# Final RMS norm and output store: per-token column totals, early gain multiply, broadcast factor in PSUM, stores in five parts

A Trainium2 kernel in raw Bass, reviewed for correctness before it was run.

## The reference

~~~python
import jax, jax.numpy as jnp
from jax import lax
import numpy as np
D_MODEL = 1024
BATCH = 1
SEQ = 256
DEPTH = 2
DEC_BATCH = 8
DEC_SEQ = 8
PAST_LEN = 256
PAGE_SIZE = 128
N_A_LAYERS = DEPTH // 2
N_B_LAYERS = DEPTH - N_A_LAYERS
A_HEADS = 8
A_DV = D_MODEL // A_HEADS
A_DK = A_DV // 2
A_HK = A_HEADS * A_DK
A_HV = A_HEADS * A_DV
A_PROJ = 2 * A_HK + 2 * A_HV + 2 * A_HEADS
MLSTM_CHUNK = 64
B_HEADS = 8
B_HD = D_MODEL // B_HEADS
B_HW = B_HEADS * B_HD
MOBA_BLOCK = 256
MOBA_TOPK = 3
PROMPT_Q_BLOCK = 16
D_FF = 2816
EPS = 1e-6
kernel_name = "yoco_mlstm_moba_macaron_step"
F32 = jnp.float32
def rmsnorm(x, g):
    xf = x.astype(F32)
    y = xf * lax.rsqrt(jnp.mean(xf * xf, axis=-1, keepdims=True) + EPS)
    return (y * g.astype(F32)).astype(x.dtype)
def swiglu(h, w_in, w_out):
    gu = h @ w_in
    g, u = jnp.split(gu, 2, axis=-1)
    return (jax.nn.silu(g) * u) @ w_out
def alibi_slopes():
    return 2.0 ** (-8.0 * jnp.arange(1, B_HEADS + 1, dtype=F32) / B_HEADS)
def mlstm_cell(q, k, v, logi, logf, c0, n0, m0, chunk):
    bt, t, nh, _ = q.shape
    dv = v.shape[-1]
    nc = t // chunk
    def to_chunks(a):
        return a.astype(F32).reshape(bt, nc, chunk, nh, -1).transpose(1, 0, 3, 2, 4)
    def gate_chunks(a):
        return a.astype(F32).reshape(bt, nc, chunk, nh).transpose(1, 0, 3, 2)
    causal = jnp.tril(jnp.ones((chunk, chunk), dtype=bool))
    def step(carry, inp):
        c, n, m = carry
        qc, kc, vc, li, lf = inp
        b = jnp.cumsum(lf, axis=-1)
        d = jnp.where(causal, b[..., :, None] - b[..., None, :] + li[..., None, :], -jnp.inf)
        inter = b + m[..., None]
        m_loc = jnp.maximum(inter, jnp.max(d, axis=-1))
        w_intra = jnp.exp(d - m_loc[..., None])
        w_inter = jnp.exp(inter - m_loc)
        sw = jnp.einsum('bhtd,bhsd->bhts', qc, kc) * w_intra
        num = w_inter[..., None] * jnp.einsum('bhtd,bhde->bhte', qc, c) + jnp.einsum('bhts,bhse->bhte', sw, vc)
        qn = w_inter * jnp.einsum('bhtd,bhd->bht', qc, n) + jnp.sum(sw, axis=-1)
        den = jnp.maximum(jnp.abs(qn), jnp.exp(-m_loc))
        hc = num / den[..., None]
        b_last = b[..., -1]
        g = b_last[..., None] - b + li
        m_new = jnp.maximum(b_last + m, jnp.max(g, axis=-1))
        a = jnp.exp(b_last + m - m_new)
        w = jnp.exp(g - m_new[..., None])
        c_new = a[..., None, None] * c + jnp.einsum('bhs,bhsd,bhse->bhde', w, kc, vc)
        n_new = a[..., None] * n + jnp.einsum('bhs,bhsd->bhd', w, kc)
        return (c_new, n_new, m_new), hc
    xs = (to_chunks(q), to_chunks(k), to_chunks(v), gate_chunks(logi), gate_chunks(logf))
    (c, n, m), hs = lax.scan(step, (c0.astype(F32), n0.astype(F32), m0.astype(F32)), xs)
    h = hs.transpose(1, 0, 3, 2, 4).reshape(bt, t, nh, dv)
    return h, c, n, m
def mlstm_mixer(h, w_in, b_gate, g_head, w_out, c0, n0, m0, chunk):
    bt, t, _ = h.shape
    proj = h @ w_in
    q, k, v, o, gates = jnp.split(proj, [A_HK, 2 * A_HK, 2 * A_HK + A_HV, 2 * A_HK + 2 * A_HV], axis=-1)
    q = q.reshape(bt, t, A_HEADS, A_DK)
    k = k.reshape(bt, t, A_HEADS, A_DK) * (A_DK ** -0.5)
    v = v.reshape(bt, t, A_HEADS, A_DV)
    gates = gates.astype(F32) + b_gate.astype(F32)
    logi = gates[..., :A_HEADS]
    logf = jax.nn.log_sigmoid(gates[..., A_HEADS:])
    hc, c, n, m = mlstm_cell(q, k, v, logi, logf, c0, n0, m0, chunk)
    hn = hc * lax.rsqrt(jnp.mean(hc * hc, axis=-1, keepdims=True) + EPS)
    hn = hn.reshape(bt, t, A_HV) * g_head.astype(F32)
    out = (jax.nn.sigmoid(o.astype(F32)) * hn).astype(h.dtype) @ w_out
    return out, c, n, m
def moba_attention(q, k, v, q_pos, q_block):
    bt, tq, nh, hd = q.shape
    tk = k.shape[1]
    nb = -(-tk // MOBA_BLOCK)
    pad = nb * MOBA_BLOCK - tk
    kb = jnp.pad(k, ((0, 0), (0, pad), (0, 0), (0, 0))).reshape(bt, nb, MOBA_BLOCK, nh, hd)
    vb = jnp.pad(v, ((0, 0), (0, pad), (0, 0), (0, 0))).reshape(bt, nb, MOBA_BLOCK, nh, hd)
    k_mean = jnp.mean(kb.astype(F32), axis=2)
    n_sel = min(MOBA_TOPK, nb)
    slopes = alibi_slopes()
    scale = hd ** -0.5
    b_idx = jnp.arange(bt)[:, None, None, None]
    h_idx = jnp.arange(nh)[None, None, :, None]
    blk_off = jnp.arange(MOBA_BLOCK, dtype=jnp.int32)
    nq = tq // q_block
    qs = q.reshape(bt, nq, q_block, nh, hd).transpose(1, 0, 2, 3, 4)
    ps = q_pos.reshape(nq, q_block)
    def attend(args):
        qc, pc = args
        own = pc // MOBA_BLOCK
        qf = qc.astype(F32)
        gate = jnp.einsum('bqhd,bnhd->bqhn', qf, k_mean)
        past = jnp.arange(nb)[None, :] < own[:, None]
        gate = jnp.where(past[None, :, None, :], gate, -jnp.inf)
        top_val, top_idx = lax.top_k(gate, n_sel)
        own_b = jnp.broadcast_to(own[None, :, None, None], (bt, q_block, nh, 1)).astype(top_idx.dtype)
        idx = jnp.concatenate([top_idx, own_b], axis=-1)
        ok = jnp.concatenate([jnp.isfinite(top_val), jnp.ones((bt, q_block, nh, 1), dtype=bool)], axis=-1)
        kg = kb[b_idx, idx, :, h_idx]
        vg = vb[b_idx, idx, :, h_idx]
        key_pos = idx[..., None] * MOBA_BLOCK + blk_off
        dist = pc[None, :, None, None, None] - key_pos
        s = jnp.einsum('bqhd,bqhnkd->bqhnk', qf, kg.astype(F32)) * scale
        s = s - slopes[None, None, :, None, None] * dist.astype(F32)
        s = jnp.where(ok[..., None] & (dist >= 0), s, -jnp.inf)
        p = jax.nn.softmax(s.reshape(bt, q_block, nh, -1), axis=-1).reshape(s.shape)
        out = jnp.einsum('bqhnk,bqhnkd->bqhd', p, vg.astype(F32))
        return out.astype(q.dtype)
    out = lax.map(attend, (qs, ps))
    return out.transpose(1, 0, 2, 3, 4).reshape(bt, tq, nh, hd)
def trunk(x, c_in, n_in, m_in, k_past, v_past, q_pos, chunk, q_block,
          g_norm, w_ffn_in, w_ffn_out, w_in_a, b_gate_a, g_head_a, w_out_a,
          g_kv, w_kv, w_q_b, w_out_b, g_final):
    bt, t, _ = x.shape
    cs, ns, ms = [], [], []
    k_new = v_new = k_all = v_all = None
    for l in range(DEPTH):
        x = x + 0.5 * swiglu(rmsnorm(x, g_norm[l, 0]), w_ffn_in[l, 0], w_ffn_out[l, 0])
        h = rmsnorm(x, g_norm[l, 1])
        if l < N_A_LAYERS:
            out, c, n, m = mlstm_mixer(h, w_in_a[l], b_gate_a[l], g_head_a[l], w_out_a[l],
                                       c_in[l], n_in[l], m_in[l], chunk)
            cs.append(c); ns.append(n); ms.append(m)
        else:
            j = l - N_A_LAYERS
            q = (h @ w_q_b[j]).reshape(bt, t, B_HEADS, B_HD)
            att = moba_attention(q, k_all, v_all, q_pos, q_block)
            out = att.reshape(bt, t, B_HW) @ w_out_b[j]
        x = x + out
        x = x + 0.5 * swiglu(rmsnorm(x, g_norm[l, 2]), w_ffn_in[l, 1], w_ffn_out[l, 1])
        if l == N_A_LAYERS - 1:
            kv = rmsnorm(x, g_kv) @ w_kv
            k_new, v_new = jnp.split(kv, 2, axis=-1)
            k_new = k_new.reshape(bt, t, B_HEADS, B_HD)
            v_new = v_new.reshape(bt, t, B_HEADS, B_HD)
            if k_past is None:
                k_all, v_all = k_new, v_new
            else:
                k_all = jnp.concatenate([k_past.astype(k_new.dtype), k_new], axis=1)
                v_all = jnp.concatenate([v_past.astype(v_new.dtype), v_new], axis=1)
    y = rmsnorm(x, g_final)
    return y, jnp.stack(cs), jnp.stack(ns), jnp.stack(ms), k_new, v_new
def setup_inputs(seed: int = 0) -> dict:
    key = jax.random.key(seed)
    ks = jax.random.split(key, 24)
    n_pages = PAST_LEN // PAGE_SIZE
    n_pool = (DEC_BATCH * n_pages * 5) // 4
    nrm = jax.random.normal
    x_prompt = nrm(ks[0], (BATCH, SEQ, D_MODEL), F32)
    x_sample = nrm(ks[1], (DEC_BATCH, DEC_SEQ, D_MODEL), F32)
    state_c = 0.1 * nrm(ks[2], (N_A_LAYERS, DEC_BATCH, A_HEADS, A_DK, A_DV), F32)
    state_n = 0.1 * nrm(ks[3], (N_A_LAYERS, DEC_BATCH, A_HEADS, A_DK), F32)
    state_m = 0.5 * nrm(ks[4], (N_A_LAYERS, DEC_BATCH, A_HEADS), F32)
    cache_k = nrm(ks[5], (n_pool, PAGE_SIZE, B_HEADS, B_HD), F32)
    cache_v = nrm(ks[6], (n_pool, PAGE_SIZE, B_HEADS, B_HD), F32)
    page_table = jax.random.permutation(ks[7], n_pool)[:DEC_BATCH * n_pages].reshape(DEC_BATCH, n_pages).astype(jnp.int32)
    g_norm = 1.0 + 0.02 * nrm(ks[8], (DEPTH, 3, D_MODEL), F32)
    w_ffn_in = nrm(ks[9], (DEPTH, 2, D_MODEL, 2 * D_FF), F32) * D_MODEL ** -0.5
    w_ffn_out = nrm(ks[10], (DEPTH, 2, D_FF, D_MODEL), F32) * D_FF ** -0.5
    w_in_a = nrm(ks[11], (N_A_LAYERS, D_MODEL, A_PROJ), F32) * D_MODEL ** -0.5
    b_gate_a = jnp.concatenate([0.1 * nrm(ks[12], (N_A_LAYERS, A_HEADS), F32),
                                3.0 + 0.1 * nrm(ks[13], (N_A_LAYERS, A_HEADS), F32)], axis=-1)
    g_head_a = 1.0 + 0.02 * nrm(ks[14], (N_A_LAYERS, A_HV), F32)
    w_out_a = nrm(ks[15], (N_A_LAYERS, A_HV, D_MODEL), F32) * A_HV ** -0.5
    g_kv = 1.0 + 0.02 * nrm(ks[16], (D_MODEL,), F32)
    w_kv = nrm(ks[17], (D_MODEL, 2 * B_HW), F32) * D_MODEL ** -0.5
    w_q_b = nrm(ks[18], (N_B_LAYERS, D_MODEL, B_HW), F32) * D_MODEL ** -0.5
    w_out_b = nrm(ks[19], (N_B_LAYERS, B_HW, D_MODEL), F32) * B_HW ** -0.5
    g_final = 1.0 + 0.02 * nrm(ks[20], (D_MODEL,), F32)
    return {"x_prompt": x_prompt, "x_sample": x_sample, "state_c": state_c, "state_n": state_n,
            "state_m": state_m, "cache_k": cache_k, "cache_v": cache_v, "page_table": page_table,
            "g_norm": g_norm, "w_ffn_in": w_ffn_in, "w_ffn_out": w_ffn_out, "w_in_a": w_in_a,
            "b_gate_a": b_gate_a, "g_head_a": g_head_a, "w_out_a": w_out_a, "g_kv": g_kv,
            "w_kv": w_kv, "w_q_b": w_q_b, "w_out_b": w_out_b, "g_final": g_final}
def reference(x_prompt, x_sample, state_c, state_n, state_m, cache_k, cache_v, page_table,
              g_norm, w_ffn_in, w_ffn_out, w_in_a, b_gate_a, g_head_a, w_out_a,
              g_kv, w_kv, w_q_b, w_out_b, g_final):
    weights = (g_norm, w_ffn_in, w_ffn_out, w_in_a, b_gate_a, g_head_a, w_out_a,
               g_kv, w_kv, w_q_b, w_out_b, g_final)
    bp, tp, _ = x_prompt.shape
    bs, ts, _ = x_sample.shape
    c0 = jnp.zeros((N_A_LAYERS, bp, A_HEADS, A_DK, A_DV), F32)
    n0 = jnp.zeros((N_A_LAYERS, bp, A_HEADS, A_DK), F32)
    m0 = jnp.zeros((N_A_LAYERS, bp, A_HEADS), F32)
    pos_p = jnp.arange(tp, dtype=jnp.int32)
    y_prompt, c_prompt, n_prompt, m_prompt, k_prompt, v_prompt = trunk(
        x_prompt, c0, n0, m0, None, None, pos_p, min(MLSTM_CHUNK, tp), PROMPT_Q_BLOCK, *weights)
    past_len = page_table.shape[1] * cache_k.shape[1]
    k_past = cache_k[page_table].reshape(bs, past_len, B_HEADS, B_HD)
    v_past = cache_v[page_table].reshape(bs, past_len, B_HEADS, B_HD)
    pos_s = past_len + jnp.arange(ts, dtype=jnp.int32)
    y_sample, c_sample, n_sample, m_sample, k_sample, v_sample = trunk(
        x_sample, state_c, state_n, state_m, k_past, v_past, pos_s, ts, 1, *weights)
    return (y_prompt, y_sample, c_prompt, n_prompt, m_prompt, k_prompt, v_prompt,
            c_sample, n_sample, m_sample, k_sample, v_sample)
_drawn_inputs = setup_inputs
def setup_inputs(seed=0):
    import zlib
    import numpy as np
    out = dict(_drawn_inputs(seed))
    spreads = {}
    factors = {'g_head_a': 5.491, 'g_kv': 8.074, 'g_final': 8.649}
    for name, (base, spread) in spreads.items():
        noise = np.random.default_rng([zlib.crc32(name.encode()), seed]).standard_normal(out[name].shape)
        drawn = base * np.exp(spread * noise) if base else spread * noise
        out[name] = __import__('jax').numpy.asarray(drawn.astype(out[name].dtype))
    for name, factor in factors.items():
        out[name] = (out[name] * factor).astype(out[name].dtype)
    return out
~~~

## The kernel before

This version passed the check below.

Parts that the change does not touch are left out, as marked.

~~~python
from contextlib import ExitStack
import concourse.bass as bass
from concourse import mybir
D = 1024
KT = D // 128
TP, NB, TS = 256, 8, 8
NS = NB * TS
T = TP + NS
FF = 2816
FK = FF // 128
HALF = FK // 2
H = 8
DK, DV = 64, 128
HP = H // 2
PAST, PAGE = 256, 128
NPG = PAST // PAGE
EPS = 1e-6
BIG = 3e38
PAIR = 2 * KT * 128
OUTU = HALF * 128
RAW = 4
QKV_UNITS, O_UNITS = 8, 4
C_ID, C_ONE, C_CAP, C_ND, C_NDS, C_BM, C_SL, C_B4 = 0, 128, 256, 704, 1088, 1376, 1384, 1392
C_COLS = 1396
QB, SLOT, RB = 4, 32, 160
R_HALF, R_MUL, R_NEG, R_DEL, R_M0 = 0, 256, 576, 896, 904
R_COLS = 1224
P_G, P_HEAD, P_BI, P_BF = 0, 64, 72, 73
P_COLS = 74
# ... lines 30 to 39 left out
def trunk_program(nc, w_in, w_out, w_a, w_oa, w_kv, w_q, w_ob, w_gate, x_in, par_in, con_in, row_in,
# ... lines 41 to 43 left out
    ALU, ACT, AX = mybir.AluOpType, mybir.ActivationFunctionType, mybir.AxisListType
    SLOPE = slopes()
    ctx = ExitStack()
    with ctx:
        def sb(name, shape, dt=f32, where=ctx):
            return where.enter_context(nc.sbuf_tensor(name, shape, dt))
        def sem(name):
            return ctx.enter_context(nc.semaphore(name))
# ... lines 52 to 126 left out
        bank = [ctx.enter_context(nc.psum_tensor(f"bank{i}", [128, 512], f32)) for i in range(8)]
# ... lines 128 to 139 left out
        kv_used = sem("cache_unit_used")
        CACHE, EARLY = 2 * NB, 2
        early_loaded = [sem(f"early_key_unit_loaded{i}") for i in range(EARLY)]
        pair_free = sem("pair_banks_evacuated")
        gate_ready = sem("gate_scaled")
        silu_ready = sem("silu_done")
        hid_ready = sem("hidden_done")
        hid_hi = sem("hidden_hi_done")
        hid_lo = sem("hidden_lo_done")
        x_ready = sem("x_chunk_ready")
        hh_done = sem("h_hi_done")
        hl_done = sem("h_lo_done")
        sq_done = sem("squares_done")
        sum_done = sem("square_sum_done")
        ssq_done = sem("square_total_done")
        root_done = sem("root_done")
        rms_done = sem("rms_done")
        s_dve = sem("vector_steps")
        s_act = sem("scalar_steps")
        s_out = sem("outputs_stored")
        s_y = sem("y_stored")
        y_done = sem("y_chunk_done")
        mo_done = sem("last_m_gathered")
        spread_set = sem("spread_zeros_set")
        cp_out_s = sem("prompt_state_stored")
        gates_mm = sem("gates_multiplied")
        wgg_done = sem("gate_weights_scaled")
        abs_done = sem("gate_abs_done")
        ln_done = sem("gate_log_done")
        dm_done = sem("m0_minus_m_done")
        mt_done = sem("m_rows_done")
        aw_done = sem("key_weight_rows_done")
        rows_a = sem("rows_by_vector_done")
        rows_b = sem("rows_by_scalar_done")
        rows_t = sem("rows_transposed")
        cols_done = sem("columns_done")
        ac_done = sem("carry_factors_done")
        acb_mm = sem("carry_factors_spread")
        o_even = sem("output_gate_even_chunk_multiplied")
        o_kept = sem("output_gate_chunk_kept")
        tanh_done = sem("output_gate_tanh_done")
        half_gain = sem("head_gains_halved")
        hs_done = sem("sample_parts_gathered")
# ... lines 183 to 236 left out
        FFN_UNITS = FK + 2 * KT
        U_FFN = [0, 0, 0, 0]
        at = 0
        U_FFN[0] = at; at += FFN_UNITS
        U_A = at; at += QKV_UNITS + O_UNITS
        U_OA = at; at += 4
        U_FFN[1] = at; at += FFN_UNITS
        U_KV = at; at += 8
        U_FFN[2] = at; at += FFN_UNITS
        U_Q = at; at += 4
        U_OB = at; at += 4
        U_FFN[3] = at; at += FFN_UNITS
        U_END = at
        RING_CACHE = CACHE - EARLY
        ORDER = (0, 2, 1, 3)
        V_BANKS = [[bank[i][:, :] for i in b] for b in ((4, 5, 6), (0, 1, 4), (4, 5, 6), (2, 3, 7))]
        V_LAST = (U_A + 3, U_A + 5, U_KV + 5, U_KV + 7)
        P_A = FK
        P_OA = P_A + 4
        P_KV = P_OA + FK
        P_Q = P_KV + 4 + FK
        P_OB = P_Q + 4
        P_FFN = [0, P_OA, P_KV + 4, P_OB]
        HALVES = {1: ((10, 0),), 2: ((10, 1),), 3: ((11, 0),), 4: ((11, 1),), 5: ((12, 0),), 6: ((12, 1),),
                  7: ((13, 0), (13, 1))}
        XB = [0, 2 * KT, 3 * KT, 5 * KT]
        block = ctx.enter_context(nc.Block())
        def cached_at(r):
            return r - U_OB - 1 + EARLY if U_OB < r <= U_OB + RING_CACHE else None
        def unit_at(r):
            return r if r <= U_OB else r - RING_CACHE
        def loads_after(r):
            return sum(16 if cached_at(q) is None else 16 * NPG for q in range(r % RAW, r + 1, RAW))
        def raw_of(n):
            return n if n <= U_OB else n + RING_CACHE
        def raw_of_cache(c):
            return U_OB + 1 + c - EARLY
        def width(n):
            return OUTU if any(f + FK <= n < f + FFN_UNITS for f in U_FFN) else PAIR
        @block.sync
        def _(sp):
            def slot_free(r):
                before = r - RAW
                if before >= 0 and cached_at(before) is None:
                    sp.wait_ge(lo_done, unit_at(before) + 1)
                elif before >= 0:
                    sp.wait_ge(kv_used, cached_at(before) + 1)
            def load(r, src, w):
                slot_free(r)
                sp.dma_start(raw[:, r % RAW, 0:w], src).then_inc(loaded[r % RAW], 16)
            def ffn(f):
                base = raw_of(U_FFN[f])
                for k in range(RAW):
                    load(base + k, w_in[f, k], PAIR)
                    if f == 0 and k == 0:
                        for m in range(KT):
                            sp.dma_start(x[:, m, :], x_in[:, m, :]).then_inc(s_x[m], 16)
                    if f == 0 and k == 1:
                        sp.dma_start(con[:, :], con_in).then_inc(s_con, 16)
                        sp.dma_start(row[:, :], row_in).then_inc(s_con, 16)
                        sp.dma_start(wg[:, :, :], w_gate).then_inc(s_con, 16)
                        sp.dma_start(pages[:, :], pt_in).then_inc(s_pg, 16)
                with sp.Fori(0, (FK - RAW) // RAW) as i:
                    for j in range(RAW):
                        sp.wait_ge(lo_done, i * RAW + (U_FFN[f] + j + 1))
                        sp.dma_start(raw[:, (base + j) % RAW, 0:PAIR],
                                     w_in[f, bass.ds(i * RAW + (RAW + j), 1)].rearrange("a p c -> p (a c)")
# ... lines 304 to 306 left out
                for k in range(2 * KT):
                    load(base + FK + k, w_out[f, k], OUTU)
            sp.dma_start(par[:, :], par_in).then_inc(s_par, 16)
            ffn(0)
            for k in range(QKV_UNITS + O_UNITS):
# ... lines 312 to 320 left out
            load(U_OB, w_ob[0], PAIR)
            sp.wait_ge(s_pg, 16)
            def page_of(c, j):
                at = NPG * (c % NB) + j
                page = sp.value_load(pages[0:1, at:at + 1], min_val=0, max_val=kc_in.shape[0] - 1)
                return (kc_in if c < NB else vc_in)[bass.ds(page, 1), :, :].rearrange("a p c -> p (a c)")
            def load_cache(c):
                r = raw_of_cache(c)
                slot_free(r)
                for j in range(NPG):
                    sp.dma_start(raw[:, r % RAW, j * 1024:j * 1024 + 1024], page_of(c, j)
                                 ).then_inc(loaded[r % RAW], 16)
            sp.wait_ge(unit_done, U_Q)
            def load_early(c, j):
                sp.dma_start(early_keys[c][j], page_of(c, j)).then_inc(early_loaded[c], 16)
            load_early(0, 0)
            load_early(0, 1)
            load_early(1, 0)
            load_cache(EARLY)
            sp.wait_ge(rms_done, 5)
            load_early(1, 1)
            for c in range(EARLY + 1, CACHE):
                load_cache(c)
            for k in range(1, 4):
                load(raw_of(U_OB + k), w_ob[k], PAIR)
            ffn(3)
            for m in range(KT):
                sp.wait_ge(y_done, m + 1)
                sp.dma_start(y_out[:, m, :], x[:, m, :]).then_inc(s_y, 16)
            sp.wait_ge(s_y, 16 * KT)
            sp.wait_ge(cn_out, 16 * H)
            sp.wait_ge(cp_out_s, 16 * H // 2)
            sp.wait_ge(s_out, 16 * 3)
        @block.tensor
        def _(pe):
            def passes(out, wh, wl, mh, ml, first, last):
                pe.matmul(out, wh, mh, start=first, stop=False)
                pe.matmul(out, wh, ml, start=False, stop=False)
                return pe.matmul(out, wl, mh, start=False, stop=last)
            def chunk(out, s, c):
                for kt in range(KT):
                    mm = chunk_part(out, s, c, kt)
                return mm
            def chunk_part(out, s, c, kt):
                w = (c * KT + kt) * 128
                return passes(out, w_hi[:, s, w:w + 128], w_lo[:, s, w:w + 128],
                              h_hi[:, kt, :], h_lo[:, kt, :], kt == 0, kt == KT - 1)
            def split_at_kt(count):
                return lambda kt: pe.wait_ge(hl_done, count + kt + 1)
            def pair_unit(n, p, n_at, p_at, h_wait=None, between=None, added=None, last_of_h=False):
                pe.wait_ge(lo_done, n + 1)
                if added:
                    pe.wait_ge(x_ready, added)
                elif p_at >= 2:
                    pe.wait_ge(pair_free, p - 1)
                b = 2 * (p_at % 2)
                if h_wait is None and not last_of_h:
                    chunk(bank[b][:, 0:T], n_at % 2, 0)
                    chunk(bank[b + 1][:, 0:T], n_at % 2, 1).then_inc(unit_done, 1)
# ... lines 380 to 393 left out
            def units_to_x(u, p, xbase, first, end, h_wait=None):
                for k in range(first, end):
                    pair_unit(u + k, p + k, u + k, p + k, h_wait if k == 0 else None,
                              added=xbase + 2 * k - 2 if k >= 2 else None, last_of_h=(k == end - 1))
            def total(j):
                pe.wait_ge(sum_done, KT * (j + 1))
                if j == 0:
                    pe.wait_ge(s_con, 48)
                else:
                    pe.wait_ge(root_done, j)
                if j in (1, 3):
                    token_totals()
                pe.matmul(bank[6][:, 0:T], ones, sqsum[:, :], start=True, stop=True).then_inc(ssq_done, 1)
            def ffn(f, h_wait, between, behind=None, values=0):
                u, p = U_FFN[f], P_FFN[f]
# ... lines 409 to 416 left out
                def out_chunk(m, m_at, wait_hidden):
                    out = bank[4 + m_at % 2][:, 0:T]
                    if m_at >= 2:
                        pe.wait_ge(x_ready, m + (XB[f] - 1))
                    for part in range(2):
                        pe.wait_ge(lo_done, m * 2 + (u + FK + part + 1))
# ... lines 423 to 446 left out
            def value_tile(s, kt, t, out):
# ... lines 448 to 456 left out
                return pe.matmul(out, hs[:, kt, :], wl, start=False, stop=last)
            def value_unit(n, half, outs, last_of_h=False, sample_wait=None):
                pe.wait_ge(lo_done, n + 1)
                ks = range(4 * half, 4 * half + 4)
# ... lines 461 to 549 left out
            def head_outputs(h):
                W = DV + 1
# ... lines 552 to 667 left out
            def prompt_outputs(h):
# ... lines 669 to 672 left out
                pe.matmul(bank[7][:, 128:256], v_tok[:, 1, h, 0:DV], pt[:, h % 2, 256:384],
                          start=False, stop=True).then_inc(pr_o, 1)
            def new_scores(r):
                for k in range(QB):
# ... lines 677 to 701 left out
            def turn_probs(i):
# ... lines 703 to 706 left out
                w = SLOT * (r % 2) + SLOT
                pe.transpose(bank[r][0:w, 256:384], ss[:, r, PAST + SLOT - w:PAST + SLOT], ident).then_inc(sm_t, 1)
            def cache_outputs(b):
                raw_at, q = raw_of_cache(NB + b), b // 4
# ... lines 711 to 736 left out
            def turn_late_outputs(g):
# ... lines 738 to 740 left out
                else:
                    pe.wait_ge(sm_lo, 1)
                    pe.wait_ge(sm_od, 1)
                pe.transpose(bank[5 - g][:, 0:128], o_rows[:, 2 * g + 1, :], ident).then_inc(sm_ot, 1)
            pe.wait_ge(pair_free, P_Q + 3)
            pe.wait_ge(x_ready, 4 * KT)
            prompt_scores(0)
            pe.wait_ge(pair_free, P_Q + 4)
# ... lines 749 to 761 left out
                if h + 1 < H:
                    cache_unit(2 * h + 2)
                    if h in (2, 4):
                        turn_probs(h - 1)
                prompt_turn(h)
                if h + 1 < H:
                    prompt_scores(h + 1)
                    cache_unit(2 * h + 3)
                    prompt_outputs(h)
                    if h in (1, 3):
                        turn_probs(h - 1)
                    if h == 5:
                        turn_early_outputs()
            turn_late_outputs(0)
            turn_late_outputs(1)
            prompt_outputs(H - 1)
            def attended_at_kt(kt):
                pe.wait_ge(pr_lo, kt + 1)
                pe.wait_ge(sm_lo, kt // 4 + 2)
            units_to_x(U_OB, P_OB, 4 * KT, 0, 4, attended_at_kt)
            ffn(3, split_at_kt(7 * KT), None, lambda: total(5))
            total(6)
        @block.scalar
        def _(sc):
            chain = Chain(sc, s_act)
            def split(n, n_at, r_val):
                for part in range(2):
                    split_half(n, n_at, r_val, part)
            def split_half(n, n_at, r_val, part):
                w = width(n_at) // 2
                if part == 0:
                    sc.wait_ge(loaded[raw_of(n_at) % RAW], r_val)
                    if n_at >= 2:
                        sc.wait_ge(unit_done, n - 1)
                sc.activation(w_hi[:, n_at % 2, part * w:part * w + w],
                              raw[:, raw_of(n_at) % RAW, part * w:part * w + w], ACT.Copy).then_inc(hi_done, 1)
            def split_at(n):
                if n < U_END:
                    split(n, n, loads_after(raw_of(n)))
            def update(j, m, norm, xr):
                sc.wait_ge(*xr)
                if norm is not None:
                    h_split(m, norm)
                square(j, m)
            def square(j, m):
                c = KT * j + m
                if c >= 2:
                    sc.wait_ge(sum_done, c - 1)
                sc.activation(sq[:, m % 2, :], x[:, m, :], ACT.Square).then_inc(sq_done, 1)
            def h_split(m, norm):
                sc.activation(h_hi[:, m, :], x[:, m, :], ACT.Copy,
                              scale=par[:, P_G + KT * norm + m:P_G + KT * norm + m + 1]).then_inc(hh_done, 1)
            def root_of(j):
                sc.wait_ge(ssq_done, j + 1)
                if j >= 1:
                    sc.wait_ge(rms_done, j)
                sc.activation(root[:, :], bank[6][:, 0:T], ACT.Sqrt, bias=epsc[:, 0:1], scale=1.0 / D
                              ).then_inc(root_done, 1)
                if j in (1, 3):
                    sc.activation(rcol[:, :], bank[6][:, 320:323], ACT.Sqrt, bias=epsc[:, 0:1], scale=1.0 / D
                                  ).then_inc(rcol_root, 1)
            def hidden(f, k, k_at):
                c = k + FK * f
                sc.wait_ge(gate_ready, c + 1)
                sc.activation(act[:, k_at % 2, :], gate[:, k_at % 2, :], ACT.Silu).then_inc(silu_ready, 1)
                sc.wait_ge(hid_ready, c + 1)
                dst = f_hi[:, k, :] if isinstance(k, int) else \
                    f_hi[:, bass.ds(k, 1), :].rearrange("p a t -> p (a t)")
                sc.activation(dst, up[:, k_at % 2, :], ACT.Copy).then_inc(hid_hi, 1)
            def ffn(f, j_out, norm, post, xbase):
                u = U_FFN[f]
                post()
                with sc.Fori(0, (FK - 2) // 4) as i:
                    for j in range(1, 5):
                        n = u + j + 1
                        split(i * 4 + n, n, i * 16 + loads_after(raw_of(n)))
                        hidden(f, i * 4 + (j - 1), j - 1)
                split_at(u + FK)
                hidden(f, FK - 2, FK - 2)
                split_at(u + FK + 1)
                hidden(f, FK - 1, FK - 1)
                split_at(u + FK + 2)
                for m in range(1, KT):
                    split_at(u + FK + 2 * m + 1)
                    update(j_out, m - 1, norm, (x_ready, xbase + m))
                    split_at(u + FK + 2 * m + 2)
            split_at(0)
            sc.wait_ge(s_par, 16)
            for m in range(KT):
                update(0, m, N_A0, (s_x[m], 16))
            sc.wait_ge(s_set, 4)
            def first_post():
                split_at(1)
                root_of(0)
                sc.wait_ge(s_con, 48)
                sc.wait_ge(sel_set, 1)
                for i in range(2):
                    sc.activation(sel[32 * i:32 * i + 8, :, :],
                                  ident[0:8, 0:8].unsqueeze(2).to_broadcast([8, H, 128]), ACT.Copy).then_inc(sel_done, 1)
            ffn(0, 1, N_A1, first_post, 0)
            def gather_samples(count):
                sc.wait_ge(hl_done, count)
                for i, part in enumerate((h_hi, h_lo)):
                    sc.activation(hs[:, :, 64 * i:64 * i + 64], part[:, :, TP:T].bitcast(f32), ACT.Copy
                                  ).then_inc(hs_done, 1)
            def keep_prompt_values(i):
                sc.wait_ge(rcol_done, i // 2 + 1)
                for t in range(2):
                    sc.wait_ge(v_mm, 2 * i + t + 1)
                    sc.activation(v_tok[:, t, 4 * (i % 2):4 * (i % 2) + 4, 0:DV],
                                  V_BANKS[i][t].rearrange("p (h d) -> p h d", h=4), ACT.Copy,
                                  scale=rcol[:, t:t + 1]).then_inc(v_kept, 1)
            def lower_sample_values(i):
                sc.wait_ge(unit_done, V_LAST[i] + 1)
                if i >= 1:
                    sc.wait_ge(v_sum, i)
                sc.activation(v_part, V_BANKS[i][2][64:128, :], ACT.Copy, scale=rcol[64:128, 2:3]).then_inc(v_half, 1)
            def tanh(c):
                sc.wait_ge(o_kept, c + 1)
                sc.activation(og[:, c, :], og[:, c, :], ACT.Tanh, scale=0.5).then_inc(tanh_done, 1)
            split_at(U_A + 1)
            update(1, KT - 1, N_A1, (x_ready, KT))
# ... lines 884 to 887 left out
            chain.link(sc.activation(fa[:, :], fa[:, :], ACT.Exp, scale=-1.0))
            sc.activation(fa[:, :], fa[:, :], ACT.Ln, bias=1.0).then_inc(ln_done, 1)
            split_at(U_A + 3)
            split_at(U_A + 4)
# ... lines 892 to 894 left out
            sc.wait_ge(mt_done, 1)
            sc.activation(rows[96:104, 0:T], mt[:, :], ACT.Exp, scale=-1.0).then_inc(rows_b, 1)
            sc.wait_ge(aw_done, 2)
            sc.activation(rows[32:40, 0:T], g40[0:8, :], ACT.Exp).then_inc(rows_b, 1)
            sc.wait_ge(rows_b, 1)
            sc.activation(neg_hl[0:8, :], neg[:, :], ACT.Copy).then_inc(neg_hi, 1)
            keep_prompt_values(0)
            split_at(U_A + 5)
# ... lines 903 to 910 left out
            sc.activation(cols[0:NS, 2, 0:96], bank[6][0:NS, 256:352], ACT.Copy)
            sc.activation(cols[:, 2, 96:104], bank[6][:, 384:392], ACT.Copy).then_inc(cols_done, 1)
            sc.wait_ge(acb_mm, 1)
            sc.activation(acb[:, :, :], bank[7][:, 0:32].rearrange("p (a h) -> p a h", a=4), ACT.Copy
                          ).then_inc(cols_done, 1)
            split_at(U_A + 8)
            def decay(h):
                sc.wait_ge(d_done, h + 1)
                sc.wait_ge(qm_done, 2 * h + 2)
                sc.activation(dmat[:, 128:256], bank[4][:, 128:256], ACT.Exp, bias=cols[:, 0, h:h + 1]).then_inc(w_done, 1)
                for part in (slice(0, 128), slice(256, 448)):
                    sc.activation(dmat[:, part], dmat[:, part], ACT.Exp).then_inc(w_done, 1)
            def head_squares(h):
# ... lines 924 to 926 left out
                sc.activation(den[:, :].unsqueeze(2),
                              bank[6][:, 0:3 * (DV + 1)].rearrange("p (t d) -> p t d", t=3)[:, :, DV:DV + 1],
                              ACT.Square).then_inc(ssq_h, 1)
                for t in range(3):
                    sc.activation(junk[:, t, :], bank[6][:, t * (DV + 1):t * (DV + 1) + DV], ACT.Square,
                                  accum_out=ssqh[:, t:t + 1]).then_inc(ssq_h, 1)
            def prompt_state(h):
                sc.wait_ge(head_st, h + 1)
                if h >= 2:
                    sc.wait_ge(cp_out_s, 16 * (h // 2))
                sc.activation(cpn[:, :], bank[2][:, 0:DV + 1], ACT.Copy).then_inc(cp_done, 1)
            def head_scale(h):
                sc.wait_ge(s_pow, h + 1)
                if h >= 1:
                    sc.wait_ge(ot_tr, h)
                for t in range(3):
                    sc.activation(ot[:, t, :], bank[6][:, t * (DV + 1):t * (DV + 1) + DV], ACT.Copy,
                                  scale=scl[:, t:t + 1]).then_inc(ot_done, 1)
            def z_split(h):
                sc.wait_ge(z_done, h + 1)
# ... lines 947 to 980 left out
            def resplit(norm, n, x_last, stage):
                for m in range(KT):
# ... lines 983 to 986 left out
                    if m == KT - 2:
                        sc.wait_ge(x_ready, x_last)
                    h_split(m, norm)
            def after_oa():
# ... lines 991 to 1028 left out
            def prompt_copy(h):
                sc.wait_ge(pr_t, h + 1)
                if h >= 2:
                    sc.wait_ge(pr_o, h - 1)
                sc.activation(pt[:, h % 2, :], bank[6][:, 0:384], ACT.Copy).then_inc(pr_tc, 1)
            def prompt_hi(h):
                sc.wait_ge(pr_o, h + 1)
                sc.activation(h_hi[:, h, 0:TP], bank[7][:, 0:TP], ACT.Copy).then_inc(pr_hi, 1)
            def sample_exp(i):
                r = ORDER[i]
# ... lines 1039 to 1044 left out
            def early_hi():
                sc.wait_ge(sm_ot, 1)
                sc.activation(h_hi[:, :, TP:TP + SLOT], bank[4][:, 0:256].rearrange("p (h x) -> p h x", h=H),
                              ACT.Copy).then_inc(sm_hi, 1)
            def late_hi(g):
                sc.wait_ge(sm_ot, g + 2)
                sc.activation(h_hi[:, 4 * g:4 * g + 4, TP + SLOT:T],
                              bank[5 - g][:, 0:128].rearrange("p (h x) -> p h x", h=QB),
                              ACT.Copy).then_inc(sm_hi, 1)
            for h in range(H):
                if h >= 1:
# ... lines 1056 to 1067 left out
                if h == 6:
                    early_hi()
            sc.wait_ge(sm_og, 1)
            sc.wait_ge(sm_r, 3)
            sample_rows(1, bank[0][:, 0:DV])
            prompt_copy(H - 1)
            late_hi(0)
            late_hi(1)
            prompt_hi(H - 1)
            split_at(U_OB + 1)
            for k in range(3):
                split_at(U_OB + 2 + k)
                for c in range(2):
                    update(5, 2 * k + c, None, (x_ready, 4 * KT + 2 * k + c + 1))
            def after_ob():
                resplit(N_B2, U_OB + 3, 5 * KT, 2)
                square(5, 6)
                square(5, 7)
                split_at(U_FFN[3] + 1)
                root_of(5)
            ffn(3, 6, None, after_ob, 5 * KT)
            update(6, KT - 1, None, (x_ready, 6 * KT))
            root_of(6)
        @block.vector
        def _(ve):
            chain = Chain(ve, s_dve)
            def split(n, n_at):
                split_half(n, n_at, 0)
                split_half(n, n_at, 1)
            def split_half(n, n_at, part):
                w = width(n_at) // 2
                c = slice(part * w, part * w + w)
                ve.wait_ge(hi_done, n * 2 + (part + 1))
                ins = ve.tensor_tensor(w_lo[:, n_at % 2, c], raw[:, raw_of(n_at) % RAW, c],
                                       w_hi[:, n_at % 2, c].bitcast(f32), ALU.subtract)
                if part:
                    ins.then_inc(lo_done, 1)
            def split_at(n):
                if n < U_END:
                    split(n, n)
            def h_lo_of(m, norm, count):
                ve.wait_ge(hh_done, count)
                ve.scalar_tensor_tensor(out=h_lo[:, m, :], in0=x[:, m, :],
                                        scalar=par[:, P_G + KT * norm + m:P_G + KT * norm + m + 1],
                                        in1=h_hi[:, m, :].bitcast(f32), op0=ALU.mult, op1=ALU.subtract
                                        ).then_inc(hl_done, 1)
            def rms_of(j):
                ve.wait_ge(root_done, j + 1)
                ve.reciprocal(rms[:, :], root[:, :]).then_inc(rms_done, 1)
                if j in (1, 3):
                    ve.wait_ge(rcol_root, j // 2 + 1)
                    ve.reciprocal(rcol[:, :], rcol[:, :]).then_inc(rcol_done, 1)
                ve.wait_ge(rms_done, j + 1)
            def scaled(f, k, k_at, p):
                b = 2 * ((P_FFN[f] + k_at) % 2)
                ve.wait_ge(unit_done, k + (U_FFN[f] + 1))
                ve.tensor_tensor(gate[:, k_at % 2, :], bank[b][:, 0:T], rms[:, :], ALU.mult).then_inc(gate_ready, 1)
                ve.tensor_tensor(up[:, k_at % 2, :], bank[b + 1][:, 0:T], rms[:, :], ALU.mult).then_inc(pair_free, 1)
            def hidden(f, k, k_at):
                c = k + FK * f
# ... lines 1128 to 1137 left out
            def add_out(f, m):
                ve.wait_ge(unit_done, U_FFN[f] + FK + 2 * m + 2)
                ve.scalar_tensor_tensor(out=x[:, m, :], in0=bank[4 + m % 2][:, 0:T], scalar=0.5,
                                        in1=x[:, m, :], op0=ALU.mult, op1=ALU.add).then_inc(x_ready, 1)
            def add_pair(u, p, k):
                ve.wait_ge(unit_done, u + k + 1)
                b = 2 * ((p + k) % 2)
                for c in range(2):
                    ve.tensor_tensor(x[:, 2 * k + c, :], bank[b + c][:, 0:T], x[:, 2 * k + c, :], ALU.add
                                     ).then_inc(x_ready, 1)
            def ffn(f, norm, hbase, post):
                u, p = U_FFN[f], P_FFN[f]
# ... lines 1150 to 1195 left out
            def keep_sample_values(i):
                ve.wait_ge(unit_done, V_LAST[i] + 1)
                ve.wait_ge(v_half, i + 1)
                ve.wait_ge(rcol_done, i // 2 + 1)
                ve.scalar_tensor_tensor(out=v_tok[0:NS, 2, 4 * (i % 2):4 * (i % 2) + 4, 0:DV],
                                        in0=V_BANKS[i][2][0:NS, :].rearrange("p (h d) -> p h d", h=4),
# ... lines 1202 to 1456 left out
            def sample_bias(i):
                r = ORDER[i]
                ve.wait_ge(kv_used, 4 * (i // 2) + 4)
                chain.link(ve.scalar_tensor_tensor(
                    out=ss[:, r, :], in0=con[:, C_NDS:C_NDS + PAST + SLOT], scalar=con[:, C_SL + r // 2:C_SL + r // 2 + 1],
                    in1=bank[r][:, 0:PAST + SLOT], op0=ALU.mult, op1=ALU.add))
                ve.tensor_reduce(sst[:, 0, r:r + 1], ss[:, r, :], AX.X, ALU.max, negate=True).then_inc(sm_m, 1)
            def spread_probs(i):
                r = ORDER[i]
# ... lines 1466 to 1471 left out
                ve.tensor_copy(p_new[own, r, :], bank[r][own, 256:384]).then_inc(sm_tc, 1)
                ve.reciprocal(sst[:, 2, r:r + 1], sst[:, 1, r:r + 1]).then_inc(sm_r, 1)
            def last_rows():
                ve.wait_ge(kv_used, 2 * NB)
# ... lines 1476 to 1497 left out
                if h in (2, 4):
                    spread_probs(h - 1)
                if h == 6:
                    early_lo()
            last_rows()
            late_lo(0)
            late_lo(1)
            prompt_lo(H - 1)
            split_at(U_OB + 1)
            for k in range(3):
                add_pair(U_OB, P_OB, k)
                split_at(U_OB + 2 + k)
            def after_ob():
                for m in range(KT):
                    if m == KT - 2:
                        add_pair(U_OB, P_OB, 3)
                    h_lo_of(m, N_B2, 7 * KT + m + 1)
                split_at(U_FFN[3] + 1)
                rms_of(5)
            ffn(3, None, 0, after_ob)
            add_out(3, KT - 1)
            rms_of(6)
            for m in range(KT):
                ve.scalar_tensor_tensor(out=x[:, m, :], in0=x[:, m, :],
                                        scalar=par[:, P_G + KT * N_FIN + m:P_G + KT * N_FIN + m + 1],
                                        in1=rms[:, :], op0=ALU.mult, op1=ALU.mult).then_inc(y_done, 1)
        @block.gpsimd
        def _(gp):
            def add_squares(j):
                for m in range(KT):
                    c = KT * j + m
                    gp.wait_ge(sq_done, c + 1)
                    if m == 0:
                        if j >= 1:
                            gp.wait_ge(ssq_done, j)
                        gp.tensor_copy(sqsum[:, :], sq[:, m % 2, :]).then_inc(sum_done, 1)
                    else:
                        gp.wait_ge(sum_done, c)
                        gp.tensor_tensor(sqsum[:, :], sqsum[:, :], sq[:, m % 2, :], ALU.add).then_inc(sum_done, 1)
            gp.memset(sel[:, :, :].bitcast(f32), 0.0).then_inc(sel_set, 1)
            gp.memset(epsc[:, :], EPS).then_inc(s_set, 1)
            gp.memset(mhalf[:, :], -0.5).then_inc(s_set, 1)
            gp.memset(v_tok[:, :, :, DV:DV + 1], 1.0).then_inc(s_set, 1)
            gp.memset(v_tok[:, 2, :, 0:DV], 0.0).then_inc(s_set, 1)
            gp.wait_ge(s_set, 4)
            add_squares(0)
            add_squares(1)
            gp.wait_ge(unit_done, U_A)
            gp.memset(neg_hl[:, :].bitcast(f32), 0.0)
            gp.memset(rows[:, T:T + 2 * TS], 1.0)
            gp.memset(rows[:, 0:T], 0.0).then_inc(zero_done, 1)
# ... lines 1549 to 1557 left out
                gp.wait_ge(s_in, h + 1)
                gp.tensor_tensor(scl[:, :], var[:, :], mhalf[:, :], ALU.pow).then_inc(s_pow, 1)
                if h % 2 == 0:
                    gp.wait_ge(cp_done, h // 2 + 1)
                    gp.dma_start(cp_out[h:h + 2].rearrange("h d v -> (h d) v"), cpn[:, :]).then_inc(cp_out_s, 16)
                gp.wait_ge(cn_done, h + 1)
                gp.dma_start(cs_out[h], cn[:, :, :]).then_inc(cn_out, 16)
                if h + 2 < H:
                    gp.dma_start(c0[:, h % 2, :, :], c0_in[h + 2]).then_inc(c0_load[h % 2], 16)
            add_squares(2)
            add_squares(3)
            gp.wait_ge(v_kept, 8)
            gp.wait_ge(v_sum, 4)
            gp.dma_start(k_out, k_all[:, :, :]).then_inc(s_out, 16)
            gp.dma_start(v_out, v_tok[:, :, :, 0:DV]).then_inc(s_out, 16)
            add_squares(4)
            gp.wait_ge(unit_done, U_Q)
            gp.memset(q_spread[:, :, :, :], 0.0).then_inc(spread_set, 1)
            gp.memset(p_spread[:, :, :, :, :], 0.0).then_inc(spread_set, 1)
            gp.memset(p_new[:, :, :], 0.0).then_inc(spread_set, 1)
            add_squares(5)
            add_squares(6)
def _constants():
    import numpy as np
    con = np.zeros((128, C_COLS), np.float32)
    p = np.arange(128)[:, None]
    con[:, C_ID:C_ID + 128] = np.eye(128)
    con[:, C_ONE:C_ONE + 128] = 1.0
    s, t = p, np.arange(256)[None, :]
    con[:, C_CAP:C_CAP + 256] = np.where(s <= t, 0.0, -BIG)
    con[:, C_CAP + 256:C_CAP + 384] = np.where(s <= t[:, :128], 0.0, -BIG)
    ts = np.arange(NS)[None, :]
    con[:, C_CAP + 384:C_CAP + 448] = np.where((p < NS) & (p // TS == ts // TS) & (p <= ts), 0.0, -BIG)
    masked = -1e30
    con[:, C_ND:C_ND + 128] = np.where(t[:, :128] <= p, t[:, :128] - p, masked)
    con[:, C_ND + 128:C_ND + 384] = np.where(t <= 128 + p, t - 128 - p, masked)
    con[:, C_NDS:C_NDS + 256] = t - (PAST + p % TS)
    tn, pn = t[:, :SLOT], p % SLOT
    con[:, C_NDS + 256:C_NDS + 256 + SLOT] = np.where((pn // TS == tn // TS) & (tn <= pn), tn - pn, masked)
    con[:, C_SL:C_SL + 2] = np.array(slopes()).reshape(2, QB).T[np.arange(128) // SLOT]
    con[:, C_BM:C_BM + 8] = p // TS == np.arange(8)[None, :]
    con[:, C_B4:C_B4 + 4] = p % 32 // TS == np.arange(4)[None, :]
    row = np.zeros((8, R_COLS), np.float32)
# ... lines 1601 to 1624 left out
def kernel(**inputs):
# ... lines 1626 to 1632 left out
    HK, HV = H * DK, H * DV
# ... lines 1634 to 1676 left out
    args = {n: nc.dram_tensor(n, v.shape, mb.dt.from_np(v.dtype), kind="ExternalInput").ap()
            for n, v in arrays.items()}
    args |= {n: nc.dram_tensor(n, s, mb.dt.float32, kind="ExternalOutput").ap() for n, s in outs.items()}
# ... lines 1680 to 1693 left out
~~~

## The change

The change shortens the tail after the last feed-forward block. Squares of the first seven chunks are reduced to per-token column totals while the eighth chunk is still being finished. The eighth chunk's squares are then added by the TensorEngine, without a GPSIMD addition. The root and reciprocal run on a [128, 3] column instead of a [128, T] tile, and an identity matmul spreads the factor over all partitions in bank 7. The ScalarEngine applies the final gain to chunks 0 to 5 early, so the VectorEngine finishes two chunks per instruction, and the stores shrink from eight to five.

~~~diff
--- before.py
+++ after.py
@@ -157,9 +157,12 @@
         s_dve = sem("vector_steps")
         s_act = sem("scalar_steps")
         s_out = sem("outputs_stored")
         s_y = sem("y_stored")
-        y_done = sem("y_chunk_done")
+        y_done = sem("y_part_done")
+        y_gained = sem("y_chunk_times_gain")
+        y_factor = sem("y_factor_spread")
+        tok_first = sem("first_seven_token_totals")
         mo_done = sem("last_m_gathered")
         spread_set = sem("spread_zeros_set")
         cp_out_s = sem("prompt_state_stored")
         gates_mm = sem("gates_multiplied")
@@ -259,8 +262,9 @@
         P_FFN = [0, P_OA, P_KV + 4, P_OB]
         HALVES = {1: ((10, 0),), 2: ((10, 1),), 3: ((11, 0),), 4: ((11, 1),), 5: ((12, 0),), 6: ((12, 1),),
                   7: ((13, 0), (13, 1))}
         XB = [0, 2 * KT, 3 * KT, 5 * KT]
+        Y_PARTS = ((0, 2), (2, 4), (4, 6), (6, 7), (7, 8))
         block = ctx.enter_context(nc.Block())
         def cached_at(r):
             return r - U_OB - 1 + EARLY if U_OB < r <= U_OB + RING_CACHE else None
         def unit_at(r):
@@ -343,12 +347,12 @@
                 load_cache(c)
             for k in range(1, 4):
                 load(raw_of(U_OB + k), w_ob[k], PAIR)
             ffn(3)
-            for m in range(KT):
-                sp.wait_ge(y_done, m + 1)
-                sp.dma_start(y_out[:, m, :], x[:, m, :]).then_inc(s_y, 16)
-            sp.wait_ge(s_y, 16 * KT)
+            for i, (m, e) in enumerate(Y_PARTS):
+                sp.wait_ge(y_done, i + 1)
+                sp.dma_start(y_out[:, m:e, :], x[:, m:e, :]).then_inc(s_y, 16)
+            sp.wait_ge(s_y, 16 * len(Y_PARTS))
             sp.wait_ge(cn_out, 16 * H)
             sp.wait_ge(cp_out_s, 16 * H // 2)
             sp.wait_ge(s_out, 16 * 3)
         @block.tensor
@@ -779,9 +783,25 @@
                 pe.wait_ge(pr_lo, kt + 1)
                 pe.wait_ge(sm_lo, kt // 4 + 2)
             units_to_x(U_OB, P_OB, 4 * KT, 0, 4, attended_at_kt)
             ffn(3, split_at_kt(7 * KT), None, lambda: total(5))
-            total(6)
+            pe.wait_ge(sum_done, KT * 6 + 7)
+            pe.wait_ge(root_done, 6)
+            for t in range(3):
+                mm = pe.matmul(bank[6][:, 320 + t:321 + t], norm_room[:, T + 128 * t:T + 128 * t + 128], ones[:, 0:1],
+                               start=True, stop=False, skip_group_check=True)
+            mm.then_inc(tok_first, 1)
+            pe.wait_ge(sq_done, KT * 7)
+            for t in range(3):
+                mm = pe.matmul(bank[6][:, 320 + t:321 + t], norm_room[:, 2 * T + 128 * t:2 * T + 128 * t + 128],
+                               ones[:, 0:1], start=False, stop=True, skip_group_check=True)
+            mm.then_inc(ssq_done, 1)
+            pe.wait_ge(rcol_done, 3)
+            for t in range(3):
+                n = min(128, T - 128 * t)
+                mm = pe.matmul(bank[7][:, 128 * t:128 * t + n], rcol[0:n, t:t + 1].to_broadcast([n, 128]),
+                               ident[0:n, 0:n], start=True, stop=True)
+            mm.then_inc(y_factor, 1)
         @block.scalar
         def _(sc):
             chain = Chain(sc, s_act)
             def split(n, n_at, r_val):
@@ -843,8 +863,11 @@
                 split_at(u + FK + 2)
                 for m in range(1, KT):
                     split_at(u + FK + 2 * m + 1)
                     update(j_out, m - 1, norm, (x_ready, xbase + m))
+                    if f == 3 and m <= 6:
+                        sc.activation(x[:, m - 1, :], x[:, m - 1, :], ACT.Copy,
+                                      scale=par[:, P_G + KT * N_FIN + m - 1:P_G + KT * N_FIN + m]).then_inc(y_gained, 1)
                     split_at(u + FK + 2 * m + 2)
             split_at(0)
             sc.wait_ge(s_par, 16)
             for m in range(KT):
@@ -1085,10 +1108,16 @@
                 square(5, 7)
                 split_at(U_FFN[3] + 1)
                 root_of(5)
             ffn(3, 6, None, after_ob, 5 * KT)
-            update(6, KT - 1, None, (x_ready, 6 * KT))
-            root_of(6)
+            sc.activation(rcol[:, 0:1], epsc[:, :], ACT.Sqrt)
+            sc.wait_ge(x_ready, 6 * KT)
+            sc.wait_ge(sum_done, KT * 6 + 7)
+            sc.wait_ge(tok_first, 1)
+            sc.activation(sq[:, 0, :], x[:, KT - 1, :], ACT.Square).then_inc(sq_done, 1)
+            sc.wait_ge(ssq_done, 7)
+            sc.activation(rcol[:, :], bank[6][:, 320:323], ACT.Sqrt, bias=epsc[:, 0:1], scale=1.0 / D
+                          ).then_inc(rcol_root, 1)
         @block.vector
         def _(ve):
             chain = Chain(ve, s_dve)
             def split(n, n_at):
@@ -1515,17 +1544,24 @@
                 split_at(U_FFN[3] + 1)
                 rms_of(5)
             ffn(3, None, 0, after_ob)
             add_out(3, KT - 1)
-            rms_of(6)
-            for m in range(KT):
-                ve.scalar_tensor_tensor(out=x[:, m, :], in0=x[:, m, :],
-                                        scalar=par[:, P_G + KT * N_FIN + m:P_G + KT * N_FIN + m + 1],
-                                        in1=rms[:, :], op0=ALU.mult, op1=ALU.mult).then_inc(y_done, 1)
+            ve.wait_ge(rcol_root, 3)
+            ve.reciprocal(rcol[:, :], rcol[:, :]).then_inc(rcol_done, 1)
+            ve.wait_ge(y_factor, 1)
+            for m, e in Y_PARTS:
+                if e - m == 2:
+                    ve.wait_ge(y_gained, e)
+                    ve.tensor_tensor(x[:, m:e, :], x[:, m:e, :], bank[7][:, 0:T].unsqueeze(1).to_broadcast([128, 2, T]),
+                                     ALU.mult).then_inc(y_done, 1)
+                else:
+                    ve.scalar_tensor_tensor(out=x[:, m, :], in0=x[:, m, :],
+                                            scalar=par[:, P_G + KT * N_FIN + m:P_G + KT * N_FIN + m + 1],
+                                            in1=bank[7][:, 0:T], op0=ALU.mult, op1=ALU.mult).then_inc(y_done, 1)
         @block.gpsimd
         def _(gp):
-            def add_squares(j):
-                for m in range(KT):
+            def add_squares(j, count=KT):
+                for m in range(count):
                     c = KT * j + m
                     gp.wait_ge(sq_done, c + 1)
                     if m == 0:
                         if j >= 1:
@@ -1575,9 +1611,9 @@
             gp.memset(q_spread[:, :, :, :], 0.0).then_inc(spread_set, 1)
             gp.memset(p_spread[:, :, :, :, :], 0.0).then_inc(spread_set, 1)
             gp.memset(p_new[:, :, :], 0.0).then_inc(spread_set, 1)
             add_squares(5)
-            add_squares(6)
+            add_squares(6, KT - 1)
 def _constants():
     import numpy as np
     con = np.zeros((128, C_COLS), np.float32)
     p = np.arange(128)[:, None]
~~~

## The check

The check is the build for the chip, then a run in the instruction-level simulator with its race detector on. The run must end, and the outputs must be finite and agree with the reference within bounds. The ways it can end:

A. it passes
B. a data race: two accesses to the same memory (SBUF, PSUM or DRAM) that nothing orders, a PSUM bank conflict among them
C. a semaphore race: a wait that different increments can meet, or an increment or clear that is not ordered with a wait and can change what the wait sees
D. deadlock or hang: instructions wait on each other for ever, whether the build finds the cycle, the simulator stops, or the run times out
E. NaN or inf turns up in an output or on the way
F. wrong values: finite, but they differ from the reference by more than the check allows
G. a read of memory that was never written or still holds another tile's data, or an access out of bounds
H. the build refuses the kernel: no space, an operand or instruction that the hardware rules do not allow, or a check of the builder such as low-precision accumulation
I. the chip stops the program with an error

## The review, before the run

**Semaphore counts**
- `sum_done`: six full rounds give 48 and `add_squares(6, KT - 1)` adds 7, so it ends at 55. The new waits ask for `KT * 6 + 7` = 55.
- `sq_done`: chunks 0 to 6 of round 6 bring it to 55, and the last Square brings it to 56 = `KT * 7`.
- `ssq_done`: rounds 0 to 5 give 6 and the second trio gives 7. GPSIMD's last round needs 6 and the ScalarEngine needs 7.
- `root_done` reaches 6. `rcol_root` and `rcol_done` reach 2 earlier and 3 here.
- `y_gained` counts 6 against waits for 2, 4 and 6. `y_done` counts 5, and `s_y` counts 80.
- No wait cycle appears. `tok_first` needs only seven summed chunks and `root_done` 6.

**Buffers**
- The last Square goes to `sq[:, 0, :]`, which held chunk 6. GPSIMD's read is closed by `sum_done` 55.
- The t = 2 slice of the first trio runs 64 columns past `sqsum`. If `sq` follows it, as the 2T offset implies, those columns lie in slot 0, and `sc.wait_ge(tok_first, 1)` closes that read.
- The second trio's t = 2 slice then overreads slot 1, which holds chunk 5's finite squares. Only rows 64 to 127 of column 322 receive the excess, and `rcol[0:n, ...]` with n = 64 drops them.
- `x` is scaled in place after its Square on the same engine. The VectorEngine waits on `y_gained`. Chunks 6 and 7 are not scaled early and take the gain in the final instruction.
- The dummy Sqrt into `rcol[:, 0:1]` precedes the real write. The chain `sq_done` → PE → `ssq_done` separates the two.
- Bank 7's attention readers finished before PE passed `pr_lo`. Bank 6's last full-width read is covered by `root_done` 6.

**Shapes**
- `rcol` broadcast as the stationary operand against `ident` gives `rcol[j, t]` on every output partition.
- The three bank 7 matmuls are each a complete group, so a later start flag harms no pending sum.
- Each final VectorEngine instruction has only one PSUM input.

**Least trusted: accumulation in bank 6, columns 320 to 322**

The first trio issues `start=True, stop=False, skip_group_check=True` for t = 0, 1, 2. The second trio then adds with `start=False, stop=True`. Three groups are therefore open together in one bank, and each covers all 128 partitions.

The Trainium skill's page "PSUM — Partial Sum Buffer" says a start matmul clears the written bits of the whole 2 KiB bank on the quadrants it writes, not only its own column. It says a later matmul without the flag overwrites where the bit is clear.

| Matmul | Written bits left among 320–322 |
|---|---|
| t = 0, start | 320 |
| t = 1, start | 321 only |
| t = 2, start | 322 only |
| t = 0, no start | 320 was clear: overwrite |
| t = 1, no start | 321 was clear: overwrite |
| t = 2, no start | 322 was set: add |

Columns 320 and 321 keep the data of chunks 0 to 6 only until the second trio overwrites them. They end with chunk 7's squares alone. Only column 322 holds the full sum.

Tokens 0 to 255, the entire prompt, get a mean square of about one eighth of the true value. Their factor is about √8 ≈ 2.8 times too large. `y_prompt` is finite and wrong, while `y_sample` (tokens 256 to 319) is right.

No semaphore is involved, and `skip_group_check=True` turns off the check that might have objected. Setting the flag only at t = 0, with t = 1 and 2 using `start=False` onto cleared bits, would keep all three sums.

**Remaining doubts**
- The layout of `norm_room` is not shown.
- The zero-step stationary operand might be refused by the build.

Chances: A 10, B 4, C 1, D 1, E 1, F 79, G 1, H 3, I 0.
Forecast: F

## The result

The version gave wrong values.

~~~text
output 0 (1, 256, 1024): relative error 1.841e+00 (under 2e-2 is asked for); farthest at (0, 2, 186): 118.80718994140625 for 37.62140655517578
output 1 (8, 8, 1024): relative error 8.716e-06 (under 2e-2 is asked for); farthest at (6, 7, 528): 5.120219707489014 for 5.11948823928833
output 2 (1, 1, 8, 64, 128): relative error 6.732e-06 (under 2e-2 is asked for); farthest at (0, 0, 1, 61, 70): -1.1724094152450562 for -1.1724333763122559
output 3 (1, 1, 8, 64): relative error 6.283e-06 (under 2e-2 is asked for); farthest at (0, 0, 1, 61): -0.5632718801498413 for -0.5632796883583069
output 4 (1, 1, 8): relative error 1.998e-06 (under 2e-2 is asked for); farthest at (0, 0, 1): 2.0459041595458984 for 2.0458972454071045
output 5 (1, 256, 8, 128): relative error 4.516e-06 (under 2e-2 is asked for); farthest at (0, 4, 6, 16): -3.138639211654663 for -3.138336658477783
output 6 (1, 256, 8, 128): relative error 4.540e-06 (under 2e-2 is asked for); farthest at (0, 8, 4, 9): 7.633866786956787 for 7.63417911529541
output 7 (1, 8, 8, 64, 128): relative error 3.897e-06 (under 2e-2 is asked for); farthest at (0, 4, 5, 9, 85): -0.8335546255111694 for -0.8335620760917664
output 8 (1, 8, 8, 64): relative error 3.152e-06 (under 2e-2 is asked for); farthest at (0, 4, 5, 25): 0.4634145498275757 for 0.4634178578853607
output 9 (1, 8, 8): relative error 1.482e-06 (under 2e-2 is asked for); farthest at (0, 2, 5): 0.8994109034538269 for 0.8994031548500061
output 10 (8, 8, 8, 128): relative error 3.834e-06 (under 2e-2 is asked for); farthest at (3, 6, 3, 23): 1.7392549514770508 for 1.7389192581176758
output 11 (8, 8, 8, 128): relative error 3.825e-06 (under 2e-2 is asked for); farthest at (3, 6, 2, 34): 0.07200761139392853 for 0.07232147455215454
~~~

## The repair

A later version passed the same check. Against the failing version:

~~~diff
--- before.py
+++ after.py
@@ -782,19 +782,19 @@
             def attended_at_kt(kt):
                 pe.wait_ge(pr_lo, kt + 1)
                 pe.wait_ge(sm_lo, kt // 4 + 2)
             units_to_x(U_OB, P_OB, 4 * KT, 0, 4, attended_at_kt)
             ffn(3, split_at_kt(7 * KT), None, lambda: total(5))
             pe.wait_ge(sum_done, KT * 6 + 7)
             pe.wait_ge(root_done, 6)
             for t in range(3):
                 mm = pe.matmul(bank[6][:, 320 + t:321 + t], norm_room[:, T + 128 * t:T + 128 * t + 128], ones[:, 0:1],
-                               start=True, stop=False, skip_group_check=True)
+                               start=(t == 0), stop=False, skip_group_check=True)
             mm.then_inc(tok_first, 1)
             pe.wait_ge(sq_done, KT * 7)
             for t in range(3):
                 mm = pe.matmul(bank[6][:, 320 + t:321 + t], norm_room[:, 2 * T + 128 * t:2 * T + 128 * t + 128],
                                ones[:, 0:1], start=False, stop=True, skip_group_check=True)
             mm.then_inc(ssq_done, 1)
             pe.wait_ge(rcol_done, 3)
             for t in range(3):
                 n = min(128, T - 128 * t)
~~~

## Why

**The fault.** The new tail sums the squares of each token in two rounds of three matmuls, into columns 320, 321 and 322 of bank 6. The first round issues `start=True, stop=False, skip_group_check=True` for every `t`, and the second adds chunk 7 with `start=False, stop=True`. Three sums are therefore open together in one bank. Each output is `bank[6][:, 320 + t:321 + t]`, all 128 partitions, so the three share every quadrant.

A start matmul clears the written bits of its whole bank on the quadrants it writes. It does not clear data, and its own column then gets its bit set.

1. First round, t = 0: bits cleared, column 320 written, its bit set.
2. First round, t = 1: bits cleared, that of column 320 among them. Only 321 is marked.
3. First round, t = 2: bits cleared again. Only 322 is marked.
4. Second round: 320 and 321 have clear bits, so their matmuls overwrite the sums of chunks 0 to 6. Column 322 has its bit set and adds.

**From there to the message.** Columns 320 and 321 serve tokens 0 to 127 and 128 to 255, which are the prompt. They hold only chunk 7's squares, 128 of the 1024 values, while the root still applies `scale=1.0 / D`. The mean square comes out near one eighth of its value and the factor near √8 ≈ 2.83 times too large.

A uniform excess of that size is an error of about 1.83, and the tool reports 1.841 for output 0. The farthest element, 118.81 for 37.62, is 3.16 times too large. That would mean chunk 7 holds about a tenth of that token's squares, a plausible departure from an eighth.

Tokens 256 to 319 are the sample and use column 322. Output 1 agrees to 8.7e-6. Outputs 2 to 11 do not pass through this norm and agree too.

**The repair.** Only one argument changes, `start=(t == 0)`. The t = 0 matmul clears the bank's bits once. The t = 1 and t = 2 matmuls then meet clear bits, overwrite whatever bank 6 held there, and set their own bits without touching column 320's. All three bits are set when the second round comes, so all three columns add.

This cures the arithmetic and does not merely silence a check: `skip_group_check=True` stands in both versions, and the fault showed only in the comparison of values. That the t = 0 matmul is issued first matters, because its start, issued later, would clear the bits that the other two had set.

**What has nothing to do with it.** The repair leaves alone the new semaphores, the seven-chunk `add_squares(6, KT - 1)`, the early gain on chunks 0 to 5, the spread through `ident` into bank 7 and the five stores. The version that passed keeps them all.

**What is not settled.** The layout of `norm_room` and the definition of the relative error are not printed. The contents of columns 320 and 321 were not dumped; they are inferred from the bit rule, the error's size, the one output that failed and the repair. Whether the group check would have objected without `skip_group_check=True` is not run.

## On a chip

Yes, it would do harm on a chip. The Trainium skill's page "PSUM — Partial Sum Buffer" reports, as measured on trn2, that a second start matmul in the same bank and quadrant makes the first group's next matmul overwrite its partial sum, with no error raised; the prompt's `y` would be too large by a similar factor.

## The review in hindsight

The review named the fault, the mechanism and the letter. What decided it was following the written bits of columns 320 to 322 through all six matmuls, instead of judging each column as a group of its own. From that came the asymmetry that the run shows: "`y_prompt` is finite and wrong, while `y_sample` (tokens 256 to 319) is right." Its factor of about 2.8 fits the reported error of 1.841, and the change it proposed, the flag only at t = 0, is the repair.

It also kept the bank 7 matmuls apart from the fault: three start flags in one bank do no harm there, because each is complete in one matmul.

The two doubts it left, the layout of `norm_room` and the zero-step stationary operand, did not bear on the result, since the version that passed keeps both.

## What to carry to other kernels

When several sums are built side by side in one PSUM bank and finished later, list the written bits after every matmul, column by column. A start flag clears the bits of the whole bank on the quadrants it writes, so while such sums are open it belongs only on the first matmul issued there; the other columns' first matmuls then overwrite without it, provided that the first one covers every quadrant they write and that nothing has set their bits since. Splitting one-shot reductions that share a bank into an early part and a late part can turn harmless repeated start flags into lost sums. The column started last survives, so one correct output beside a wrong one is no comfort.
